# A change to a kernel

A Trainium2 kernel in raw Bass. Each change is traced through the code before it is run; then its result is given, and at the end why.

## The inputs

From the reference program:

~~~python
D_MODEL = 1024
BATCH = 1
SEQ = 256
DEPTH = 2
HEAD_DIM = 64
ROPE_DIM = HEAD_DIM // 4
ROPE_THETA = 500000.0
NORM_EPS = 1e-6
NEG_INF = -1e30
FORCE_SCORE = 1e6
NSA_HEADS = 8
NSA_KV_GROUPS = 2
NSA_HPG = NSA_HEADS // NSA_KV_GROUPS
CMP_LEN = 32
CMP_STRIDE = 16
SLC_BLOCK = 64
SLC_TOPK = 16
WINDOW = 512
FOX_HEADS = 8
Q_BLOCK = 128
SLC_SUB = 32
NSA_Q = NSA_HEADS * HEAD_DIM
NSA_KV = NSA_KV_GROUPS * HEAD_DIM
NSA_GATES = 3 * NSA_HEADS
FOX_W = FOX_HEADS * HEAD_DIM
A_SPLITS = (NSA_Q, NSA_KV, NSA_KV, NSA_KV, NSA_KV, NSA_KV, NSA_KV, NSA_GATES, FOX_W, FOX_W, FOX_W, FOX_HEADS)
IN_A_WIDTH = sum(A_SPLITS)
MIX_A_WIDTH = NSA_Q + FOX_W
GLA_HEADS = 4
GLA_DK = D_MODEL // 2
GLA_DV = D_MODEL
GLA_DK_HEAD = GLA_DK // GLA_HEADS
GLA_DV_HEAD = GLA_DV // GLA_HEADS
GLA_RANK = 16
GLA_TAU = 16.0
GLA_CHUNK = 64
C_SPLITS = (GLA_DK, GLA_DK, GLA_DV, GLA_DV, GLA_RANK)
IN_C_WIDTH = sum(C_SPLITS)
D_FF = ((8 * D_MODEL // 3 + 127) // 128) * 128
N_EXPERTS = 8
TOP_K = 2
~~~

The reference program's inputs, by name, type and shape:

~~~text
x: float32 [1, 256, 1024]
a_norm: float32 [1, 1024]
a_w_in: float32 [1, 1024, 2848]
a_q_norm: float32 [1, 64]
a_k_norm: float32 [1, 64]
a_pe_k: float32 [1, 32, 64]
a_pe_v: float32 [1, 32, 64]
a_cmp_k_w1: float32 [1, 2048, 64]
a_cmp_k_w2: float32 [1, 64, 64]
a_cmp_v_w1: float32 [1, 2048, 64]
a_cmp_v_w2: float32 [1, 64, 64]
a_gate_bias: float32 [1, 24]
a_fox_q_norm: float32 [1, 64]
a_fox_k_norm: float32 [1, 64]
a_fox_f_bias: float32 [1, 8]
a_w_out: float32 [1, 1024, 1024]
f_norm: float32 [1, 1024]
f_w_gate: float32 [1, 1024, 2816]
f_w_up: float32 [1, 1024, 2816]
f_w_down: float32 [1, 2816, 1024]
c_norm: float32 [1, 1024]
c_w_in: float32 [1, 1024, 3088]
c_w_a2: float32 [1, 16, 512]
c_b_a: float32 [1, 512]
c_o_norm: float32 [1, 256]
c_w_out: float32 [1, 1024, 1024]
m_norm: float32 [1, 1024]
m_router: float32 [1, 1024, 8]
m_w_gate: float32 [1, 8, 1024, 2816]
m_w_up: float32 [1, 8, 1024, 2816]
m_w_down: float32 [1, 8, 2816, 1024]
~~~

## The kernel

This version passes the check below. Parts that the changes do not touch are left out, as marked.

~~~python
from contextlib import ExitStack
from itertools import product
import concourse.bass as bass
import numpy as np
from concourse import mybir
F32 = mybir.dt.float32
F32R = mybir.dt.float32r
BF16 = mybir.dt.bfloat16
I32 = mybir.dt.int32
U32 = mybir.dt.uint32
ALU = mybir.AluOpType
ACT = mybir.ActivationFunctionType
AX = mybir.AxisListType
P = 128
SEQ, DM = 256, 1024
NT = SEQ // P
NK = DM // P
HD = 64
NH = 8
NG = 2
NCMP = 15
EPS = 1e-6
NEG = -1e30
DFF = 2816
CH = 256
NCH = DFF // CH
BLK = 512
UB = 4
RAW = 8
SPLIT = 4
NE = 8
# ... lines 32 to 35 left out
GH = 4
# ... lines 37 to 41 left out
U_FFN = U_A_OUT + 2 * NK // UB
CHUNK_UNITS = (NK + 4) // UB
U_C_IN = U_FFN + NCH * CHUNK_UNITS
U_C_OUT = U_C_IN + C_IN_CG * NK // UB
U_MOE = U_C_OUT + 2 * NK // UB
EXP_UNITS = NCH * CHUNK_UNITS
# ... lines 48 to 52 left out
C_ID, C_TRI, C_ONES, C_IOTA, C_LEV = 0, 128, 256, 384, 512
# ... lines 54 to 58 left out
C_REP = C_HMASK + 8
C_FOLD = C_REP + 2 * P
C_TOK = C_FOLD + NE
C_END = C_TOK + NT
# ... lines 63 to 68 left out
R_END = R_PE + 2 * 16
def constants():
# ... lines 71 to 76 left out
    for l in range(NLEV - 1):
        w = 1 << l
        late = i[i // w % 2 == 1]
# ... lines 80 to 102 left out
def masks():
    i = np.arange(P)
    m = np.zeros((P, 512 + P), np.float32)
    late = np.where(i[:, None] >= i[None, :], 0.0, NEG)
# ... lines 107 to 110 left out
def trunk(nc, x_d, w_d, const_d, mask_d, small_d, comp_d, wa2_d, row_d, out_d):
    ctx = ExitStack()
    with ctx:
# ... lines 114 to 124 left out
        hT_hi = sb("hT_hi", [P, NK, SEQ], F32R)
        hT_lo = sb("hT_lo", [P, NK, SEQ], F32R)
        sw = sb("sw", [P, 384], F32R)
        cst = sb("cst", [P, C_END])
        msk_bits = sb("msk_bits", [P, 512 + P], mybir.dt.uint16)
        msk = msk_bits[:, :].bitcast(BF16)
        sml = sb("sml", [P, R_END])
        wa2 = sb("wa2", [32, 512])
        ss = sb("ss", [P, NT])
        rstd = sb("rstd", [P, NT])
# ... lines 135 to 138 left out
        mxi = sb("mxi", [P, 2, 8], U32)
# ... lines 140 to 151 left out
        sw_router = sw[:, 0:128].rearrange("p (k w n) -> p k w n", k=NK, w=2)
# ... lines 153 to 157 left out
        ones = cst[:, C_ONES:C_ONES + P]
        iota = cst[:, C_IOTA:C_IOTA + P]
        mident = msk[:, 512:512 + P]
        bank = [ctx.enter_context(nc.psum_tensor(f"bank{i}", [P, 512], F32)) for i in range(8)]
# ... lines 162 to 229 left out
        hact = sb("hact", [P, 2, CH])
# ... lines 231 to 233 left out
        hng = sb("hng", [P, NT, DM])
        y_hi = sb("y_hi", [P, DM], F32R)
        y_lo = sb("y_lo", [P, DM], F32R)
        disp = sb("disp", [P, NT, P])
# ... lines 238 to 243 left out
        norm_row, zero_row = picks[:, 3, :], picks[0:1, 2, :]
# ... lines 245 to 251 left out
        lg = cf(16).rearrange("p (t n) -> p t n", t=2)
        mx = cf(16).rearrange("p (t n) -> p t n", t=2)
        idf = cf(16).rearrange("p (t n) -> p t n", t=2)
        ee = cf(2)
        w12 = cf(4).rearrange("p (t n) -> p t n", t=2)
        oh = cf(2 * 16).rearrange("p (w t n) -> p w t n", w=2, t=2)
        gate = cf(24).rearrange("p (t n) -> p t n", t=2)
        slot = cf(24).rearrange("p (t n) -> p t n", t=2)
        picked = cf(16).rearrange("p (t n) -> p t n", t=2)
        cur = cf(4).rearrange("p (w t) -> p w t", w=2)
# ... lines 262 to 270 left out
        token_id = cst[:, C_TOK:C_TOK + NT]
        NAMES = """x_in x_in1 ident_in gain_in const_in tile0 late_in w_hi w_lo units_used x_ready ss rstd root_diag roots_psum roots
            hT_psum hT_hi hT sw_hi sw_lo
            dve_chain act_chain pool_chain
            y_hi xg_hi h2_hi m_h2_hi proj kc_psum kc blk hid hid_in tanh gelu cmp2
            cmp2_sb kcmp_ss kcmp_rstd kcmp kcmpT_psum kcmpT vrep vbd head_ss head_rstd head_done gate_z
# ... lines 277 to 283 stand in the diff
        s_loaded = [sem(f"loaded{i}") for i in range(RAW)]
        def turned_before(g):
            return sum(NT * NK if j in GAINED else NT * 2 for j in range(g))
        def gain_col(g, k):
            return R_ON + k % 2 if g == 4 else R_NORM + NK * GAINED[g] + k
        def turned_at(g, t, k):
            return turned_before(g) + (t * NK + k + 1 if g in GAINED else t * 2 + k // 4 + 1)
        def loads_before(slot_, u):
            return len(range(slot_, u, RAW))
        att_units = []
# ... lines 294 to 317 left out
        def _(sp):
# ... lines 319 to 323 left out
            sp.dma_start(cst[:, C_ID:C_ID + P], const_d[:, C_ID:C_ID + P]).then_inc(S["ident_in"], 16)
            sp.dma_start(sml[:, :], small_d[:, :]).then_inc(S["gain_in"], 16)
# ... lines 326 to 328 left out
            sp.dma_start(cst[:, C_ID + P:C_END], const_d[:, C_ID + P:C_END]).then_inc(S["const_in"], 16)
            fetch(2)
            for dst, src in ((arena[:, scr0:scr0 + 2176], comp_d[:, :]), (msk_bits[:, :], mask_d[:, :]),
                             (wa2[:, :], wa2_d[:, :])):
                sp.dma_start(dst, src).then_inc(S["late_in"], 16)
# ... lines 334 to 351 left out
            sp.wait_ge(S["route"], 1)
# ... lines 353 to 368 left out
        def _(pool):
            chain = [0]
            def link(ins):
                chain[0] += 1
                ins.then_inc(S["pool_chain"], 1)
                pool.wait_ge(S["pool_chain"], chain[0])
# ... lines 375 to 396 left out
            pool.wait_ge(S["mixed"], NT * GH)
            nc.gpsimd.dma_start(norm_row, row_d[:, :]).then_inc(S["norm_row"], 16)
            norm(3)
            pool.wait_ge(S["hng"], NT)
            for t in range(NT):
                nc.gpsimd.dma_start(tokens_d[t * P:(t + 1) * P, :], hng[:, t, :]).then_inc(S["tokens_out"], 16)
# ... lines 403 to 408 left out
            def fetch_rows(n):
                pool.wait_ge(S["xg_psum"], 2 * (n - 1))
# ... lines 411 to 427 left out
        def _(pe):
            mm = nc.tensor.matmul
            def mm3(out_, a_hi, a_lo, b_hi, b_lo, start, stop):
# ... lines 431 to 438 stand in the diff
                        last = nc.tensor.transpose(bank[TURN_BANKS[g][t][half]][:, j * P:(j + 1) * P],
                                                   src[:, t, k * P:(k + 1) * P], ident)
                    last.then_inc(S["hT_psum"], 1)
            def turned_k(g, t, k):
                if g in GAINED or k % 4 == 0:
                    pe.wait_ge(S["hT"], turned_at(g, t, k))
            def keep_busy(n, b):
                for _ in range(n):
                    mm(bank[b][:, :], mident, msk[:, 0:512], start=True, stop=True)
            def small_products(g, parts, dst):
                for k in range(NK):
                    turned_k(g, 1, k)
                    w = parts[:, k, :, :].rearrange("p w n -> p (w n)")
                    mm(dst, w, hT_hi[:, k, :], start=(k == 0), stop=False)
                    last = mm(dst, w, hT_lo[:, k, :], start=False, stop=(k == NK - 1))
                return last
# ... lines 455 to 457 left out
            def group(u0, cg, banks, width=BLK):
                for k in range(NK):
                    b = cg * NK + k
                    if b % UB == 0:
                        pe.wait_ge(S["w_lo"], u0 + b // UB + 1)
                    w_h, w_l = block_at(u0, b)
                    for t in range(NT):
                        last = mm3(bank[banks[t]][:, 0:width], hT_hi[:, k, t * P:(t + 1) * P],
                                   hT_lo[:, k, t * P:(t + 1) * P], w_h[:, 0:width], w_l[:, 0:width],
# ... lines 467 to 478 stand in the diff
                            pe.wait_ge(S["w_lo"], u0 + b // UB + 1)
                        w_h, w_l = block_at(u0, b)
                        last = mm3(bank[banks[t]][:, :], hT_hi[:, k, t * P:(t + 1) * P],
                                   hT_lo[:, k, t * P:(t + 1) * P], w_h, w_l, k == 0, k == NK - 1)
                        if t == NT - 1 and b % UB == UB - 1:
                            last.then_inc(S["units_used"], 1)
                    if t == 0:
                        last.then_inc(S["tile0"], 1)
            pe.wait_ge(S["ident_in"], 16)
            transposes(x, 0, 0, lambda half: pe.wait_ge(S["x_in"], 16))
            def in_group(cg):
                if cg >= 2:
                    pe.wait_ge(S["proj"], 2 * (cg - 1))
# ... lines 492 to 597 left out
            def turn(u):
# ... lines 599 to 760 left out
            def group_with(u0, cg, banks, middle):
                for k in range(NK):
                    b = cg * NK + k
                    if b % UB == 0:
                        pe.wait_ge(S["w_lo"], u0 + b // UB + 1)
# ... lines 766 to 792 left out
            mix_values(1)
            by_tile(U_C_IN, 5, (2, 3), None, (1, 4),
# ... lines 795 to 826 stand in the diff
                for j in range(4):
                    c = slice((half * 4 + j) * P, (half * 4 + j + 1) * P)
                    last = nc.tensor.transpose(bank[b][:, j * P:(j + 1) * P], hn[:, rows, c], ident)
                last.then_inc(S["xg_psum"], 1)
# ... lines 831 to 839 left out
            def expert(e, base, par, fresh=False, drain=False, second=False):
                def split_unit(pos):
                    pe.wait_ge(S["w_lo"], e * EXP_UNITS + (U_MOE + pos + 1))
# ... lines 843 to 859 left out
                def m_down(c):
# ... lines 861 to 865 left out
                    for a in range(2):
# ... lines 867 to 870 left out
                                       first and j == 0, final and j == 1)
                        if c == NCH - 1 and a == 0:
# ... lines 873 to 879 stand in the diff
                    for half in range(2):
                        if c == 0:
                            pe.wait_ge(S["xg"], e * 2 + half + 1)
# ... lines 883 to 885 left out
                    if fresh and not drain and c == 3:
                        pe.wait_ge(S["ranks"], 1)
                        for i, (w, t) in enumerate(product(range(2), range(NT))):
                            last = mm(bank[6][:, 0:NE], at_rank[:, i, :], ids[:, w, t, :], start=(i == 0), stop=(i == 3))
# ... lines 890 to 896 stand in the diff
                            last = mm(bank[6][:, 2 * P:2 * P + 1], disp[:, t, :], cur[:, 1, t:t + 1],
                                      start=(t == 0), stop=(t == NT - 1))
# ... lines 899 to 905 left out
                if drain:
                    m_hidden_T(NCH - 1)
                    m_down(NCH - 2)
                    m_down(NCH - 1)
# ... lines 910 to 916 stand in the diff
            with pe.Fori(NE, NE + OVER_ROUNDS) as e:
                with pe.If(n_over > e - NE):
                    expert(e, U_END, 0, fresh=True, drain=True, second=True)
        @block.scalar
        def _(act):
            A = nc.scalar.activation
            def norm(n, t):
                if n == 0:
                    act.wait_ge(S[("x_in", "x_in1")[t]], 16)
                elif n == 2:
                    act.wait_ge(S["x_ready"], 4 + 2 * (t + 1))
                else:
                    act.wait_ge(S["x_ready"], (0, 0, 0, 8)[n] + 3 + t)
                A(hn[:, t, :], x[:, t, :], ACT.Square, accum_out=ss[:, t:t + 1]).then_inc(S["ss"], 1)
            def split(u):
                act.wait_ge(s_loaded[u % RAW], 16 * (u // RAW + 1))
                if u >= SPLIT:
                    act.wait_ge(S["units_used"], u - SPLIT + 1)
                nc.scalar.copy(whi[:, u % SPLIT, :, :], raw[:, u % RAW, :, :]).then_inc(S["w_hi"], 1)
            def turned(g, t):
                cols = slice(t * P, (t + 1) * P)
                for half in range(2):
                    src = bank[TURN_BANKS[g][t][half]]
                    act.wait_ge(S["hT_psum"], 4 * g + 2 * t + half + 1)
                    if g not in GAINED:
                        nc.scalar.copy(hT_hi[:, half * 4:half * 4 + 4, cols],
                                       src[:, :].rearrange("p (k n) -> p k n", k=4)).then_inc(S["hT_hi"], 1)
                        continue
                    for j in range(4):
                        k = half * 4 + j
                        gc = gain_col(g, k)
                        A(hT_hi[:, k, cols], src[:, j * P:(j + 1) * P], ACT.Copy, scale=sml[:, gc:gc + 1])\
                          .then_inc(S["hT_hi"], 1)
# ... lines 950 to 958 left out
            for parts, src in small_weights:
                nc.scalar.copy(parts[:, :, 0, :], src).then_inc(S["sw_hi"], 1)
            act.wait_ge(S["rstd"], 1)
            for cg in range(A_IN_CG):
                split(2 * cg + 4)
                w = FRONT_WIDTH.get(cg, BLK)
                act.wait_ge(S["units_used"], 2 * (cg + 1))
# ... lines 966 to 970 left out
                if cg == 2:
                    act.wait_ge(S["hid_in"], 1)
                    A(gel[0:HD, 1, 0:60], gel[0:HD, 2, 0:60], ACT.Tanh, scale=0.7978845608028654).then_inc(S["tanh"], 1)
                    act.wait_ge(S["gate_z"], 1)
                    A(gat, gat, ACT.Exp, scale=-1.0).then_inc(S["gate_e"], 1)
                    act.wait_ge(S["fox_z"], 1)
                    A(fz[:, 2, :], fz[:, 1, :], ACT.Exp, scale=-1.0).then_inc(S["act_chain"], 1)
# ... lines 978 to 992 left out
            for u in range(AU):
# ... lines 994 to 998 left out
                for j in range(n):
                    last = A(pbuf[:, u % 2, j * kw:(j + 1) * kw], bank[SCORE_BANKS[u % 3]][:, j * kw:(j + 1) * kw], ACT.Exp,
                             scale=HD ** -0.5, bias=negm[:, seq_of(u), h0 + j:h0 + j + 1],
# ... lines 1002 to 1043 left out
            for h in range(GH):
                A(gz.rearrange("p (t h n) -> p t h n", t=NT, h=GH)[:, :, h, :],
                  bank[4 + h // 2][:, h % 2 * SEQ:(h % 2 + 1) * SEQ].rearrange("p (t n) -> p t n", t=NT),
                  ACT.Identity, bias=sml[:, R_BA + h:R_BA + h + 1]).then_inc(S["zb"], 1)
            act.wait_ge(S["zb"], GH)
            A(ge, gz, ACT.Abs).then_inc(S["absz"], 1)
            act.wait_ge(S["absz"], 1)
            A(ge, ge, ACT.Exp, scale=-1.0).then_inc(S["act_chain"], 1)
            act.wait_ge(S["act_chain"], 2)
            A(ge, ge, ACT.Ln, bias=1.0).then_inc(S["soft"], 1)
            split(U_C_IN + 4)
            act.wait_ge(S["logd"], 1)
            A(ga, gz, ACT.Exp, scale=1.0 / 16.0).then_inc(S["decay"], 1)
            split(U_C_IN + 5)
            split(U_C_IN + 6)
            def vr(cg, only=None):
                half = cg % 2
                for t in range(NT) if only is None else (only,):
                    if cg == 5 and t == 0:
                        act.wait_ge(S["tile0"], 4)
                    else:
                        act.wait_ge(S["units_used"], U_C_IN + 2 * (cg + 1))
                    dst = (gv if cg < 4 else gr)[:, t, half * BLK:(half + 1) * BLK]
                    b = bank[(0, 2, 0, 2)[cg - 2] + t]
                    A(dst, b[:, :], ACT.Copy if cg < 4 else ACT.Silu, scale=rstd[:, t:t + 1]).then_inc(S["gla_vr"], 1)
            def level_copy(l):
# ... lines 1070 to 1075 left out
                nc.scalar.copy(block_of(level_k(l), l - 1, 1), block_of(level_k(l - 1), l - 1, 1))                  .then_inc(S["lev_copy"], 1)
            def far_copy():
# ... lines 1078 to 1081 left out
                nc.scalar.copy(block_of(kfar, NLEV - 1, 1), block_of(level_k(NLEV - 1)[:, 0:512], NLEV - 1, 1))                  .then_inc(S["lev_copy"], 1)
# ... lines 1083 to 1101 left out
            split(U_C_IN + 10)
            level_copy(6)
            far_copy()
            split(U_C_IN + 11)
            vr(4)
            act.wait_ge(S["lev_psum"], NLEV + 3)
            nc.scalar.copy(far, bank[LEVEL_BANKS[NLEV]][:, :]).then_inc(S["far_sb"], 1)
# ... lines 1109 to 1117 stand in the diff
            split(U_C_OUT + 3)
# ... lines 1119 to 1133 stand in the diff
                               bank[(3, 7)[half]][:, :].rearrange("p (k n) -> p k n", k=4)).then_inc(S["xg_hi"], 1)
            def store_sums(e):
                act.wait_ge(S["units_used"], U_MOE + (e + 1) * EXP_UNITS)
                if e:
                    act.wait_ge(S["y_stored"], 16 * e)
                for half in range(2):
                    nc.scalar.copy(ybuf[:, half * BLK:(half + 1) * BLK], bank[4 + half][:, :]).then_inc(S["y_out"], 1)
# ... lines 1141 to 1148 left out
            def expert(e, base, par, loads, fresh=False, drain=False, second=False):
                def split_unit(pos):
# ... lines 1151 to 1156 left out
                    nc.scalar.copy(whi[:, u % SPLIT, :, :], raw[:, u % RAW, :, :]).then_inc(S["w_hi"], 1)
                def hidden_turned(c):
                    act.wait_ge(S["m_h2T_psum"], e * NCH + (c + 1))
                    nc.scalar.copy(h2_hi[:, (par + c) % 2, :], bank[2][:, 0:CH]).then_inc(S["m_h2_hi"], 1)
# ... lines 1161 to 1165 left out
                for c in range(NCH):
# ... lines 1167 to 1169 left out
                    act.wait_ge(S["units_used"], e * EXP_UNITS + (U_MOE + pos_g(c, 1, fresh) + 1))
                    A(sg[:, (par + c) % 2, :], bank[(par + c) % 2][:, 0:CH], ACT.Silu).then_inc(S["m_silu"], 1)
# ... lines 1172 to 1174 left out
                    if drain and c == TURN:
                        act.wait_ge(S["combT_psum"], e - NE + 2)
                        nc.scalar.copy(gslot[:, :], bank[6][:, 2 * P:2 * P + 1])
                        nc.scalar.copy(combT[:, :, :], bank[6][:, 0:2 * P].rearrange("p (t n) -> p t n", t=NT))\
                          .then_inc(S["combT"], 1)
                    if not drain and c in (GATHER + 2, GATHER + 3):
                        fetched(e + 1, 1 - par, c - GATHER - 2)
                    if c >= 2 or not fresh:
                        split_unit(pos_d(c - 2, drain) + SPLIT)
# ... lines 1184 to 1191 stand in the diff
            act.wait_ge(S["route"], 1)
            n_over = act.value_load(ovi[0:1, 0:1], min_val=0, max_val=OVER_ROUNDS)
            with act.Fori(NE, NE + OVER_ROUNDS) as e:
# ... lines 1195 to 1197 left out
        def _(dve):
            V = nc.vector
            chain = [0]
            def link(ins):
                chain[0] += 1
                ins.then_inc(S["dve_chain"], 1)
                dve.wait_ge(S["dve_chain"], chain[0])
# ... lines 1205 to 1209 left out
            def split(u):
                dve.wait_ge(S["w_hi"], u + 1)
                V.tensor_tensor(low[:, u % RAW, :, :], raw[:, u % RAW, :, :], whi[:, u % SPLIT, :, :].bitcast(F32),
                                ALU.subtract).then_inc(S["w_lo"], 1)
            def turned(g, t):
                cols = slice(t * P, (t + 1) * P)
                for half in range(2):
                    src = bank[TURN_BANKS[g][t][half]]
                    if g not in GAINED:
                        at = (slice(None), slice(half * 4, half * 4 + 4), cols)
                        dve.wait_ge(S["hT_hi"], turned_at(g, t, half * 4))
                        V.tensor_tensor(hT_lo[at], src[:, :].rearrange("p (k n) -> p k n", k=4),
                                        hT_hi[at].bitcast(F32), ALU.subtract).then_inc(S["hT"], 1)
                        continue
                    dve.wait_ge(S["hT_hi"], turned_at(g, t, half * 4 + 3))
                    for j in range(4):
                        k = half * 4 + j
                        gc = gain_col(g, k)
# ... lines 1228 to 1230 left out
            def residual(u0, cg, t, banks, tiles):
                if t == 0:
                    dve.wait_ge(S["tile0"], tiles)
                else:
                    dve.wait_ge(S["units_used"], u0 + 2 * (cg + 1))
                xs = x[:, t, cg * BLK:(cg + 1) * BLK]
                V.tensor_tensor(xs, xs, bank[banks[cg][t]][:, :], ALU.add).then_inc(S["x_ready"], 1)
# ... lines 1238 to 1270 left out
            for v in range(2):
                dve.wait_ge(S["kc_psum"], v + 1)
                src = bank[v][0:HD, :].rearrange("p (g n) -> p g n", g=NG)
# ... lines 1274 to 1461 left out
                    V.tensor_tensor(xs, xs, bank[4 + 2 * t + half][:, :], ALU.add).then_inc(S["x_ready"], 1)
# ... lines 1463 to 1520 left out
            def take(l):
# ... lines 1522 to 1525 left out
                src = bank[LEVEL_BANKS[l]][:, :].rearrange("p (m b w) -> p m b w", m=NT * GH, w=w)
                if l == NLEV - 1:
                    V.tensor_copy(dst[0:64], src[0:64]).then_inc(S["lev_taken"], 1)
                    return
                mask = cst[:, C_LEV + 64 * l:C_LEV + 64 * (l + 1)].bitcast(U32).rearrange("p (b w) -> p b w", w=w)
                V.copy_predicated(dst, bc(mask, 1, NT * GH), src).then_inc(S["lev_taken"], 1)
            def mixed(t, heads_):
                dve.wait_ge(S["gla_rstd"], t + 1)
                for h in heads_:
# ... lines 1535 to 1537 left out
                    V.scalar_tensor_tensor(gm[:, t, h * 256:(h + 1) * 256], b[:, i % 2 * 256:(i % 2 + 1) * 256],
                                           ors[:, i:i + 1], gr[:, t, h * 256:(h + 1) * 256], ALU.mult, ALU.mult)                     .then_inc(S["mixed"], 1)
# ... lines 1540 to 1555 left out
            split(U_C_IN + 10)
            take(5)
            level_up(6)
            level_up(7)
            split(U_C_IN + 11)
            take(6)
# ... lines 1562 to 1570 stand in the diff
            residual(U_C_OUT, 0, 0, C_OUT_BANKS, 5)
            split(U_C_OUT + 3)
            residual(U_C_OUT, 0, 1, C_OUT_BANKS, 5)
            split(U_MOE)
# ... lines 1575 to 1602 stand in the diff
                link(V.reciprocal(w12[:, :, 0], w12[:, :, 0]))
                link(V.tensor_tensor(w12[:, :, 1], w12[:, :, 0], ee, ALU.mult))
                link(V.memset(gate[:, :, :], 0.0))
                for t in range(NT):
# ... lines 1607 to 1615 stand in the diff
                R = OVER_ROUNDS
                link(V.tensor_tensor_scan(over[:, 1, :], ones[:, 0:8], over[:, 0, :], 0.0, ALU.mult, ALU.add))
                V.tensor_copy(ovf[:, 0:1], over[:, 1, 7:8])
                link(V.tensor_tensor(osel, bc(over[:, 1, :], 1, R), bc(iota[:, 1:R + 1], 2, NE), ALU.is_equal))
                link(V.tensor_tensor(osel, osel, bc(over[:, 0, :], 1, R), ALU.mult))
                for col in (slot, gate):
                    link(V.tensor_tensor(ovt, bc(col[:, :, 0:NE], 2, R), bc(osel, 1, NT), ALU.mult))
                    link(V.tensor_reduce(col[:, :, NE:NE + R], ovt, AX.X, ALU.add))
                link(V.tensor_scalar(slot[:, :, NE:NE + R], slot[:, :, NE:NE + R], -float(CAP), None, ALU.add))
# ... lines 1625 to 1637 stand in the diff
            def ranks():
                link(V.tensor_tensor(spot, oh, bc(slot[:, :, 0:NE], 1, 2), ALU.mult))
                link(V.tensor_reduce(four(rank_of), spot, AX.X, ALU.add))
                for i in range(4):
                    V.tensor_scalar(at_rank[:, i, :], iota, rank_of[:, i:i + 1], None, ALU.is_equal)
                V.tensor_tensor(ids, oh, bc(bc(token_id, 1, 2), 3, NE), ALU.mult).then_inc(S["ranks"], 1)
            def positions():
# ... lines 1645 to 1650 left out
                V.tensor_scalar(sums_at, pos, float(Y_NONE), None, ALU.add).then_inc(S["sums_at"], 1)
                link(V.tensor_tensor(four(w_kept), four(kept), w12.rearrange("p t w -> p w t"), ALU.mult))
            def combine(w, t):
                i = 2 * w + t
                dve.wait_ge(S["picks_in"], 64)
                dve.wait_ge(S["x_ready"], X_MOE + i)
                V.scalar_tensor_tensor(x[:, t, :], picks[:, i, :], w_kept[:, i:i + 1], x[:, t, :], ALU.mult, ALU.add)\
# ... lines 1658 to 1666 stand in the diff
                    ys = slice(half * BLK, (half + 1) * BLK)
                    V.scalar_tensor_tensor(y_lo[:, ys], bank[4 + half][:, :], gslot[:, 0:1], y_hi[:, ys].bitcast(F32),
                                           ALU.mult, ALU.subtract).then_inc(S["ysb"], 1)
            def scattered(kth):
                for i in range(4):
# ... lines 1672 to 1674 left out
                    V.tensor_tensor(xs, xs, bank[DRAIN_BANKS[i]][:, :], ALU.add).then_inc(S["x_ready"], 1)
            def expert(e, base, par, fresh=False, drain=False, second=False):
                def split_unit(pos):
# ... lines 1678 to 1680 left out
                    dve.wait_ge(S["w_hi"], e * EXP_UNITS + (U_MOE + pos + 1))
                    V.tensor_tensor(low[:, u % RAW, :, :], raw[:, u % RAW, :, :],
                                    whi[:, u % SPLIT, :, :].bitcast(F32), ALU.subtract).then_inc(S["w_lo"], 1)
                def hidden_lower(c):
                    dve.wait_ge(S["m_h2_hi"], e * NCH + (c + 1))
                    V.tensor_tensor(h2_lo[:, (par + c) % 2, :], bank[2][:, 0:CH],
                                    h2_hi[:, (par + c) % 2, :].bitcast(F32), ALU.subtract).then_inc(S["m_h2T"], 1)
# ... lines 1688 to 1693 left out
                for c in range(NCH):
                    split_unit(pos_g(c, 0, fresh) + SPLIT)
                    dve.wait_ge(S["m_silu"], e * NCH + (c + 1))
                    V.tensor_tensor(hact[:, (par + c) % 2, :], sg[:, (par + c) % 2, :],
                                    bank[(par + c) % 2][:, CH:2 * CH], ALU.mult).then_inc(S["m_hact"], 1)
                    split_unit(pos_g(c, 1, fresh) + SPLIT)
                    if c or not fresh:
                        hidden_lower(c - 1)
# ... lines 1702 to 1707 stand in the diff
                        if c == GATHER:
                            overflow()
                        if c == NCH - 2:
                            positions()
                        if c == TURN + 1:
                            dve.wait_ge(S["xg_psum"], 2)
                            prepare(NE - 1, 1)
                    if drain and not fresh and c in (6, 7, 8, 9):
                        combine((c - 6) // 2, c % 2)
                    if not drain and c in (GATHER + 2, GATHER + 3):
                        fetched_lower(e + 1, 1 - par, c - GATHER - 2)
                    if c >= 2 or not fresh:
                        split_unit(pos_d(c - 2, drain) + SPLIT)
                if drain:
# ... lines 1722 to 1734 stand in the diff
            n_over = dve.value_load(ovi[0:1, 0:1], min_val=0, max_val=OVER_ROUNDS)
            with dve.Fori(NE, NE + OVER_ROUNDS) as e:
                with dve.If(n_over > e - NE):
                    expert(e, U_END, 0, fresh=True, drain=True, second=True)
def pack_blocks(w):
    rows, cols = w.shape
# ... lines 1741 to 1757 left out
def layout(inp):
# ... lines 1759 to 1773 left out
    for e in range(NE):
        blocks = pack_ffn(a(inp["m_w_gate"])[0, e], a(inp["m_w_up"])[0, e], a(inp["m_w_down"])[0, e])
        units = blocks.reshape(NCH, CHUNK_UNITS, UB, P, BLK).transpose(0, 1, 3, 2, 4).reshape(NCH, CHUNK_UNITS, P, -1)
        at = U_MOE + e * EXP_UNITS
# ... lines 1778 to 1780 left out
    for at, name in ((R_QN, "a_q_norm"), (R_KN, "a_k_norm"), (R_FQ, "a_fox_q_norm"), (R_FK, "a_fox_k_norm"),
                     (R_GB, "a_gate_bias"), (R_FB, "a_fox_f_bias")):
# ... lines 1783 to 1796 left out
    return {"x": a(inp["x"])[0], "weights": stream, "constants": constants(), "masks": masks(), "small": small,
            "compress": comp, "w_a2": np.tile(a(inp["c_w_a2"])[0], (2, 1)),
            "norm_row": np.tile(a(inp["m_norm"])[0], (P, 1))}
ARENA = 15616
GAINED = {0: 0, 2: 1, 3: 2, 4: None, 5: 3}
TURN_BANKS = {0: ((0, 1), (2, 3)), 1: ((0, 1), (2, 3)), 2: ((2, 3), (4, 5)), 3: ((0, 1), (2, 3)),
              4: ((0, 1), (2, 3)), 5: ((0, 1), (2, 3))}
A_OUT_BANKS, C_OUT_BANKS = ((4, 5), (6, 7)), ((6, 4), (7, 5))
LEVEL_BANKS = (6, 7, 4, 5, 6, 7, 4, 5)
# ... lines 1806 to 1811 stand in the diff
    nc = bacc.Bacc("TRN2", target_bir_lowering=False, num_devices=1)
    arrays = {k: np.ascontiguousarray(v) for k, v in layout(inputs).items()}
    d = {k: nc.dram_tensor("in_" + k, v.shape, mybir.dt.from_np(v.dtype), kind="ExternalInput").ap()
         for k, v in arrays.items()}
    out = nc.dram_tensor("out", (SEQ, DM), F32, kind="ExternalOutput").ap()
    trunk(nc, d["x"], d["weights"], d["constants"], d["masks"], d["small"], d["compress"], d["w_a2"],
          d["norm_row"], out)
    r = run_bass_kernel_spmd(nc, [{"in_" + k: v for k, v in arrays.items()}], core_ids=[0])
    return r.results[0]["out"].reshape(1, SEQ, DM)
~~~

## The check

Each version is built for the chip and then run in the instruction-level simulator with its race detector on. The run must end, and the outputs must be finite and agree with the reference within bounds. A version can fail by a data race, a semaphore race, a deadlock, NaN or inf, wrong values, a read of memory that it has not written, or a refusal by the build. The simulator fills memory that was never written with NaN and refuses most reads of bytes that still belong to an earlier tile.

## Change 1, to the kernel above

~~~diff
--- before.py
+++ after.py
@@ -277,7 +277,7 @@
             gate_e fox_z fox_l fox_lf cum aug headT_psum headT foxT_psum foxT cmp_s cmp_d cmp_e cmp_p
             cmp_pT_psum cmp_pT cmp_o scores rowmax probs probsT_psum probsT pv o_done gu silu hact h2T_psum
             h2T a1 a1_sb z zb absz soft logd decay gla_qk gla_vr lev lev_copy lev_psum lev_taken far_sb gla_o gla_ss
-            gla_rstd mixed first_rows logitsT_psum logitsT logits gap gap_exp picked rank count route disp
+            gla_rstd mixed first_rows logits rows_hi gap gap_exp picked rank count route disp
             combT_psum combT xg_psum xg cur m_silu m_hact m_h2T_psum m_h2T ysb scat out
             norm_row zeroed zero_out hng tokens_out ranks table slot_token rows_even rows_odd y_out y_stored sums_at picks_in first_half""".split()
         S = {n: sem(n) for n in NAMES}
@@ -431,8 +431,8 @@
                 mm(out_, a_hi, b_hi, start=start, stop=False)
                 mm(out_, a_hi, b_lo, start=False, stop=False)
                 return mm(out_, a_lo, b_hi, start=False, stop=stop)
-            def transposes(src, g, t, ready):
-                for half in range(2):
+            def transposes(src, g, t, ready, halves=(0, 1)):
+                for half in halves:
                     ready(half)
                     for j in range(4):
                         k = half * 4 + j
@@ -467,12 +467,14 @@
                                    k == 0, k == NK - 1)
                     if b % UB == UB - 1:
                         last.then_inc(S["units_used"], 1)
-            def by_tile(u0, cg, banks, turn=None, hook_at=None, hook=None):
+            def by_tile(u0, cg, banks, turn=None, hook_at=None, hook=None, late_at=None, late=None):
                 for t in range(NT):
                     for k in range(NK):
                         b = cg * NK + k
                         if (t, k) == hook_at:
                             hook()
+                        if (t, k) == late_at:
+                            late()
                         if turn is not None:
                             turned_k(turn, t, k)
                         if t == 0 and b % UB == 0:
@@ -795,32 +797,41 @@
                     lambda: transposes(gm, 4, 0, lambda half: pe.wait_ge(S["mixed"], 2 * (half + 1))))
             by_tile(U_C_OUT, 0, C_OUT_BANKS[0], 4, (0, 4),
                     lambda: transposes(gm, 4, 1, lambda half: pe.wait_ge(S["mixed"], GH + 2 * (half + 1))))
+            def tokens_ready(half):
+                pe.wait_ge(S["x_ready"], 8 + 2 + 2 * half)
+            def logits(t, chunks):
+                for k in chunks:
+                    turned_k(5, t, k)
+                    w = sw_router[:, k, :, :].rearrange("p w n -> p (w n)")
+                    at = slice(t * P, (t + 1) * P)
+                    mm(bank[LOGIT_BANKS[t]][:, 0:2 * NE], hT_hi[:, k, at], w, start=(k == 0), stop=False)
+                    last = mm(bank[LOGIT_BANKS[t]][:, 0:2 * NE], hT_lo[:, k, at], w, start=False, stop=(k == NK - 1))
+                if k == NK - 1:
+                    last.then_inc(S["logits"], 1)
             by_tile(U_C_OUT, 1, C_OUT_BANKS[1], None, (1, 2),
-                    lambda: transposes(x, 5, 0, lambda half: pe.wait_ge(S["x_ready"], 8 + 1 + 2 * half)))
-            transposes(x, 5, 1, lambda half: pe.wait_ge(S["x_ready"], 8 + 2 + 2 * half))
-            keep_busy(3, 5)
-            small_products(5, sw_router, bank[4][0:16, 0:SEQ]).then_inc(S["logitsT_psum"], 1)
-            keep_busy(3, 5)
-            pe.wait_ge(S["logitsT"], 1)
-            for t in range(NT):
-                last = mm(bank[4][:, SEQ + t * 8:SEQ + t * 8 + 8], hact[0:16, 0, t * P:(t + 1) * P],
-                          cst[0:16, C_FOLD:C_FOLD + NE], start=True, stop=True)
-            last.then_inc(S["logits"], 1)
-            keep_busy(12, 5)
+                    lambda: transposes(x, 5, 0, lambda half: pe.wait_ge(S["x_ready"], 8 + 1 + 2 * half)),
+                    (1, 6), lambda: transposes(x, 5, 1, tokens_ready, (0,)))
+            logits(0, range(0, 4))
+            transposes(x, 5, 1, tokens_ready, (1,))
+            logits(0, range(4, NK))
+            logits(1, range(NK))
+            keep_busy(4, 5)
             pe.wait_ge(S["picked"], 1)
             mm(bank[1][:, 0:8], tri, picked[:, 0, :], start=True, stop=True)
             mm(bank[1][:, 8:16], ones, picked[:, 0, :], start=True, stop=False)
+            mm(bank[2][:, 0:8], ones, picked[:, 0, :], start=True, stop=False)
+            pe.wait_ge(S["picked"], 2)
             mm(bank[1][:, 8:16], tri, picked[:, 1, :], start=False, stop=True).then_inc(S["rank"], 1)
-            mm(bank[2][:, 0:8], ones, picked[:, 0, :], start=True, stop=False)
             mm(bank[2][:, 0:8], ones, picked[:, 1, :], start=False, stop=True).then_inc(S["count"], 1)
-            def dispatch(k):
-                pe.wait_ge(S["hng"], NT)
+            def dispatch(k, rows):
+                if rows is hng:
+                    pe.wait_ge(S["hng"], NT)
                 pe.wait_ge(S["disp"], k + 1)
                 for half in range(2):
                     for j in range(4):
                         c = slice((half * 4 + j) * P, (half * 4 + j + 1) * P)
                         for t in range(NT):
-                            last = mm(bank[(3, 7)[half]][:, j * P:(j + 1) * P], hng[:, t, c], disp[:, t, :],
+                            last = mm(bank[(3, 7)[half]][:, j * P:(j + 1) * P], rows[:, t, c], disp[:, t, :],
                                       start=(t == 0), stop=(t == NT - 1))
                     last.then_inc(S["xg_psum"], 1)
             def turn_rows(half, rows, b):
@@ -873,7 +884,7 @@
                             last.then_inc(S["first_half"], 1)
                     last.then_inc(S["units_used"], 1)
                 if second:
-                    dispatch(e - NE + 2)
+                    dispatch(e - NE + 2, hng)
                 for c in range(NCH):
                     if c >= 2 or not fresh:
                         pe.wait_ge(S["m_hact"], e * NCH + (c - 1))
@@ -890,7 +901,7 @@
                         last.then_inc(S["table"], 1)
                     if drain and c == TURN:
                         pe.wait_ge(S["disp"], e - NE + 3)
-                        pe.wait_ge(S["cur"], (e - NE + 2) * 2 + 2)
+                        pe.wait_ge(S["cur"], (e - NE + 2) * 2)
                         for t in range(NT):
                             nc.tensor.transpose(bank[6][:, t * P:(t + 1) * P], disp[:, t, :], ident)
                         for t in range(NT):
@@ -910,7 +921,7 @@
                     pe.wait_ge(S["combT"], e - NE + 2)
                     scatter(e - NE + 1)
             keep_busy(4, 5)
-            dispatch(0)
+            dispatch(0, x)
             for e in range(NE):
                 expert(e, U_MOE + e * EXP_UNITS, e % 2, fresh=(e == 0), drain=(e == NE - 1))
             n_over = pe.value_load(ovi[0:1, 0:1], min_val=0, max_val=OVER_ROUNDS)
@@ -1109,9 +1120,9 @@
             split(U_C_IN + 12)
             square_sums(0)
             square_sums(1)
+            split(U_C_IN + 13)
             vr(5, 0)
             turned(4, 0)
-            split(U_C_IN + 13)
             vr(5, 1)
             turned(4, 1)
             split(U_C_OUT + 2)
@@ -1119,15 +1130,17 @@
             split(U_MOE)
             turned(5, 0)
             norm(3, 0)
-            split(U_MOE + 1)
             turned(5, 1)
             norm(3, 1)
-            act.wait_ge(S["logitsT_psum"], 1)
-            nc.scalar.copy(hact[0:16, 0, :], bank[4][0:16, 0:SEQ]).then_inc(S["logitsT"], 1)
+            split(U_MOE + 1)
             split(U_MOE + 2)
-            split(U_MOE + 3)
-            act.wait_ge(S["gap"], 1)
-            A(ee, ee, ACT.Exp).then_inc(S["gap_exp"], 1)
+            def first_rows(half):
+                act.wait_ge(S["xg_psum"], half + 1)
+                for j in range(4):
+                    k = half * 4 + j
+                    gc = gain_col(5, k)
+                    A(hT_hi[:, k, 0:P], bank[(3, 7)[half]][:, j * P:(j + 1) * P], ACT.Copy, scale=sml[:, gc:gc + 1])\
+                     .then_inc(S["rows_hi"], 1)
             def fetched(n, par, half):
                 act.wait_ge(S["xg_psum"], n * 2 + half + 1)
                 nc.scalar.copy(hT_hi[:, half * 4:half * 4 + 4, par * P:(par + 1) * P],
@@ -1184,8 +1197,11 @@
                 if drain:
                     hidden_turned(NCH - 1)
                     final_sums(e - NE + 1, (e + 1) * EXP_UNITS + U_MOE)
-            for half in range(2):
-                fetched(0, 0, half)
+            first_rows(0)
+            first_rows(1)
+            split(U_MOE + 3)
+            act.wait_ge(S["gap"], 1)
+            A(ee, ee, ACT.Exp).then_inc(S["gap_exp"], 1)
             for e in range(NE):
                 first = U_MOE + e * EXP_UNITS
                 expert(e, first, e % 2, lambda pos: 16 * ((first + pos) // RAW + 1), fresh=(e == 0), drain=(e == NE - 1))
@@ -1562,9 +1578,9 @@
             split(U_C_IN + 12)
             mixed(0, (0, 1))
             mixed(0, (2, 3))
+            split(U_C_IN + 13)
             turned(4, 0)
             mixed(1, (0, 1))
-            split(U_C_IN + 13)
             mixed(1, (2, 3))
             turned(4, 1)
             split(U_C_OUT + 2)
@@ -1575,28 +1591,23 @@
             residual(U_C_OUT, 1, 0, C_OUT_BANKS, 6)
             turned(5, 0)
             residual(U_C_OUT, 1, 1, C_OUT_BANKS, 6)
-            split(U_MOE + 1)
+            link(V.memset(slot[:, :, :], -1.0))
             turned(5, 1)
-            dve.wait_ge(S["rstd"], 4)
+            def pick(t):
+                dve.wait_ge(S["logits"], t + 1)
+                link(V.tensor_reduce(lg[:, t, :], bank[LOGIT_BANKS[t]][:, 0:2 * NE].rearrange("p (w n) -> p n w", w=2),
+                                     AX.X, ALU.add))
+                link(V.max(mx[:, t, :], lg[:, t, :]))
+                link(V.max_index(mxi[:, t, :], mx[:, t, :], lg[:, t, :]))
+                link(V.tensor_copy(idf[:, t, :], mxi[:, t, :]))
+                V.tensor_scalar(oh[:, 0, t, :], iota[:, 0:8], idf[:, t, 0:1], None, ALU.is_equal)
+                link(V.tensor_scalar(oh[:, 1, t, :], iota[:, 0:8], idf[:, t, 1:2], None, ALU.is_equal))
+                V.tensor_tensor(picked[:, t, :], oh[:, 0, t, :], oh[:, 1, t, :], ALU.add).then_inc(S["picked"], 1)
             def normed(t):
                 V.scalar_tensor_tensor(hng[:, t, :], x[:, t, :], rstd[:, t:t + 1], norm_row, ALU.mult, ALU.mult)\
                  .then_inc(S["hng"], 1)
-            dve.wait_ge(S["norm_row"], 16)
-            normed(0)
-            dve.wait_ge(S["logits"], 1)
-            for t in range(NT):
-                link(V.tensor_scalar(lg[:, t, :], bank[4][:, SEQ + 8 * t:SEQ + 8 * t + 8], rstd[:, t:t + 1], None,
-                                     ALU.mult))
-            for t in range(NT):
-                link(V.max(mx[:, t, :], lg[:, t, :]))
-                link(V.max_index(mxi[:, t, :], mx[:, t, :], lg[:, t, :]))
-            link(V.tensor_copy(idf, mxi[:, :, :]))
-            V.tensor_tensor(ee, mx[:, :, 1], mx[:, :, 0], ALU.subtract).then_inc(S["gap"], 1)
-            for t in range(NT):
-                for w in range(2):
-                    V.tensor_scalar(oh[:, w, t, :], iota[:, 0:8], idf[:, t, w:w + 1], None, ALU.is_equal)
-            link(V.memset(slot[:, :, :], -1.0))
-            V.tensor_tensor(picked, oh[:, 0, :, :], oh[:, 1, :, :], ALU.add).then_inc(S["picked"], 1)
+            pick(0)
+            pick(1)
             def gates():
                 dve.wait_ge(S["gap_exp"], 1)
                 link(V.tensor_scalar(w12[:, :, 0], ee, 1.0, None, ALU.add))
@@ -1607,9 +1618,8 @@
                     link(V.tensor_scalar(gate[:, t, 0:8], oh[:, 0, t, :], w12[:, t, 0:1], None, ALU.mult))
                     link(V.scalar_tensor_tensor(gate[:, t, 0:8], oh[:, 1, t, :], w12[:, t, 1:2], gate[:, t, 0:8],
                                                 ALU.mult, ALU.add))
-            normed(1)
             dve.wait_ge(S["rank"], 1)
-            dve.wait_ge(S["picked"], 1)
+            dve.wait_ge(S["picked"], 2)
             link(V.tensor_tensor(slot[:, :, 0:8], bank[1][:, 0:16].rearrange("p (t n) -> p t n", t=NT), picked, ALU.mult))
             link(V.tensor_scalar(slot[:, :, 0:8], slot[:, :, 0:8], -1.0, None, ALU.add))
             def overflow():
@@ -1625,13 +1635,18 @@
                 link(V.tensor_tensor(osel, osel, bc(iota[:, 0:NE], 1, R), ALU.mult))
                 link(V.tensor_reduce(ovf[:, 1:1 + R], osel, AX.X, ALU.add))
                 V.tensor_copy(ovi[:, :], ovf[0:1, :]).then_inc(S["route"], 1)
-            def prepare(col, k, before_gates=None):
+            def prepare_first():
+                dve.wait_ge(S["rstd"], 4)
+                V.tensor_scalar(disp[:, 0, :], iota, slot[:, 0, 0:1], rstd[:, 0:1], ALU.is_equal, ALU.mult)
+                V.tensor_scalar(disp[:, 1, :], iota, slot[:, 1, 0:1], rstd[:, 1:2], ALU.is_equal, ALU.mult)\
+                 .then_inc(S["disp"], 1)
+                link(V.tensor_tensor(ee, mx[:, :, 1], mx[:, :, 0], ALU.subtract))
+                V.tensor_tensor(ee, ee, rstd[:, :], ALU.mult).then_inc(S["gap"], 1)
+            def prepare(col, k):
                 V.tensor_copy(cur[:, 0, :].unsqueeze(2), slot[:, :, bass.ds(col, 1)]).then_inc(S["cur"], 1)
-                dve.wait_ge(S["cur"], k * 2 + 1)
+                dve.wait_ge(S["cur"], k * 2 - 1)
                 V.tensor_scalar(disp[:, 0, :], iota, cur[:, 0, 0:1], None, ALU.is_equal)
                 V.tensor_scalar(disp[:, 1, :], iota, cur[:, 0, 1:2], None, ALU.is_equal).then_inc(S["disp"], 1)
-                if before_gates is not None:
-                    before_gates()
                 V.tensor_copy(cur[:, 1, :].unsqueeze(2), gate[:, :, bass.ds(col, 1)]).then_inc(S["cur"], 1)
             def four(a_):
                 return a_.rearrange("p (w t) -> p w t", w=2)
@@ -1658,9 +1673,17 @@
                  .then_inc(S["x_ready"], 1)
             def fetched_lower(n, par, half):
                 at = (slice(None), slice(half * 4, half * 4 + 4), slice(par * P, (par + 1) * P))
-                dve.wait_ge(S["xg_hi"], n * 2 + half + 1)
+                dve.wait_ge(S["xg_hi"], n * 2 + half - 1)
                 V.tensor_tensor(hT_lo[at], bank[(3, 7)[half]][:, :].rearrange("p (k n) -> p k n", k=4),
                                 hT_hi[at].bitcast(F32), ALU.subtract).then_inc(S["xg"], 1)
+            def first_lower(half):
+                for j in range(4):
+                    k = half * 4 + j
+                    gc = gain_col(5, k)
+                    dve.wait_ge(S["rows_hi"], k + 1)
+                    last = V.scalar_tensor_tensor(hT_lo[:, k, 0:P], bank[(3, 7)[half]][:, j * P:(j + 1) * P],
+                                                  sml[:, gc:gc + 1], hT_hi[:, k, 0:P].bitcast(F32), ALU.mult, ALU.subtract)
+                last.then_inc(S["xg"], 1)
             def sums_lower(kth):
                 for half in range(2):
                     dve.wait_ge(S["y_hi"], kth * 2 + half + 1)
@@ -1702,6 +1725,8 @@
                     if fresh and not drain:
                         if c == 2:
                             ranks()
+                        if c == 5:
+                            gates()
                         if c == 4:
                             dve.wait_ge(S["table"], 1)
                             V.tensor_copy(slot_token, bank[6][:, 0:NE]).then_inc(S["slot_token"], 1)
@@ -1722,13 +1747,17 @@
                     hidden_lower(NCH - 1)
                     sums_lower(e - NE + 1)
                     scattered(e - NE + 1)
-            prepare(0, 0, gates)
-            for half in range(2):
-                fetched_lower(0, 0, half)
+            prepare_first()
+            split(U_MOE + 1)
+            first_lower(0)
+            dve.wait_ge(S["norm_row"], 16)
+            normed(0)
+            first_lower(1)
+            split(U_MOE + 2)
+            split(U_MOE + 3)
+            normed(1)
             dve.wait_ge(S["count"], 1)
             link(V.tensor_scalar(over[:, 0, :], bank[2][:, 0:8], float(CAP), None, ALU.is_gt))
-            split(U_MOE + 2)
-            split(U_MOE + 3)
             for e in range(NE):
                 expert(e, U_MOE + e * EXP_UNITS, e % 2, fresh=(e == 0), drain=(e == NE - 1))
             dve.wait_ge(S["route"], 1)
@@ -1806,6 +1835,7 @@
 DRAIN_BANKS = (6, 7, 0, 1)
 GLA_BANKS = (6, 7, 4, 5)
 SCORE_BANKS = (0, 1, 6)
+LOGIT_BANKS = (6, 4)
 def kernel(**inputs):
     import concourse.bacc as bacc
     from concourse.bass_utils import run_bass_kernel_spmd
~~~

### Trace

1. Hunks in order.
- NAMES: `logitsT_psum`, `logitsT` dropped, `rows_hi` added; `xg_hi` stays.
- `transposes` gains `halves`; `by_tile` gains a second hook.
- PE router: `logits` into banks 6 and 4, columns 0:16; tile 1 transposes split over banks 2, 3; `picked` counts to 2; banks 1, 2 matmuls reordered.
- `dispatch(k, rows)`; `dispatch(0, x)`; PE `cur` wait lowered by 2.
- ACT: `split(U_C_IN + 13)` earlier; `first_rows` replaces `fetched(0, ...)`; `split(U_MOE + 1..3)` and the Exp move.
- DVE: `split(U_C_IN + 13)` earlier; `pick`; `prepare_first`; `cur` and `xg_hi` waits lowered by 2; `first_lower`; `gates()` at c == 5; `normed` and `split(U_MOE + 1)` later.
- `LOGIT_BANKS = (6, 4)`.

2. `x_ready` numbering. DVE order is residual (0,0), (0,1), (1,0), (1,1), giving 9, 10, 11, 12. Tile 0 waits 9 and 11, tile 1 waits 10 and 12, as before. The late hook at (1,6) needs only 10, which rests on `units_used` of group 0, issued earlier by PE. Half 1 needs 12, which follows the end of group 1; PE waits for it after `logits(0, range(0, 4))`, which needs `hT` from `turned(5, 0)`, run on DVE before residual (1,1). No cycle here.

3. Logit banks. `C_OUT_BANKS = ((6, 4), (7, 5))`: bank 6 is read by residual (0,0), value 9, and bank 4 by residual (0,1), value 10; PE has waited on both before `logits`. The bank 6 group is interrupted by transposes into bank 3 only. `pick(0)` reads bank 6 after `logits` 1 while PE writes bank 4, a different bank. `keep_busy(4, 5)` writes bank 5 after the wait for 12. Shapes: lhsT [128,128], rhs [128,16], both float32r, output [128,16]. The rearrange `p (w n) -> p n w` sums hi and lo parts. Missing rstd is a positive row scale, so the top two indices hold.

4. Banks 1 and 2. The `ones` matmul into bank 2 now follows `picked` 1 only. Bank 2 held tile 1 half 0; `logits(1)` waited `hT` for every k (g = 5 is in GAINED), so ACT and DVE reads are complete. In bank 1, the `start=True` at columns 8:16 comes after the finished 0:8 group, as before. The groups are sound.

5. `pick`. The first `oh` write has no increment; the second is linked and the add follows the wait, one DVE instruction later. The memset of `slot` is linked. `picked` 2 is awaited before `slot` is formed.

6. `cur` counts. Old `prepare(0, 0)` gave 2 increments; `prepare_first` gives none. `prepare(NE - 1, 1)` increments to 1 and waits 1·2−1 = 1, then to 2. PE at e = 7: (7−8+2)·2 = 2. At e = 8: k = 2 waits 3, PE waits 4. `disp`: 1 from `prepare_first`, `dispatch(0)` waits 1. All agree.

7. `xg_hi`. ACT no longer calls `fetched(0, ...)`, so `fetched(1, 1, 0)` gives 1; `fetched_lower(1, 1, 0)` waits 2+0−1 = 1, half 1 waits 2; n = 7 half 1 waits 14 = 7·2. `xg` still gets 2 from `first_lower`, for PE's e·2+half+1. Consistent.

8. `first_rows` against `first_lower`: can ACT and DVE touch one bank together? ACT, half 0, issues four activations reading `bank[3][:, j*P:(j+1)*P]`, j = 0..3, each `.then_inc(S["rows_hi"], 1)`. DVE runs `dve.wait_ge(S["rows_hi"], k + 1)` per j. For j = 0 it waits 1 and reads bank 3 columns 0:128 on all 128 partitions. At that moment ACT has finished only j = 0; its reads of columns 128:256, 256:384, 384:512 wait on nothing from DVE. The same holds for j = 1, 2, and for bank 7 with k = 4, 5, 6 (waits 5, 6, 7 while ACT goes to 8). The Trainium skill, "PSUM — Partial Sum Buffer", states that a ScalarE read and a VectorE read in one bank and quadrant collide even on disjoint columns, with wrong data read, and that guarding goes by bank. The existing `turned` guards exactly this: `dve.wait_ge(S["hT_hi"], turned_at(g, t, half * 4 + 3))` waits for all four ACT reads before DVE's first. `first_lower` lacks that: DVE's j = 0 read and ACT's j = 1..3 reads of bank 3 are unordered on every schedule. This is a PSUM bank conflict.

9. Is that point reached without deadlock? ACT `split(U_MOE + 1)` and `(U_MOE + 2)` need `units_used` ≥ U_MOE−2 and U_MOE−1, both given by the end of C_OUT. `first_rows` needs `xg_psum` from `dispatch(0, x)`, which needs `disp`, which needs `rstd` 4 from pool's `norm(3)` after ACT's `norm(3, 1)`; its body is left out. DVE `split(U_MOE + 1)` finds `w_hi` given. `split(U_C_IN + 13)` on ACT needs `units_used` U_C_IN+10, the value `vr(4)` already waited on. The path is open.

10. `dispatch(0, x)` ordering and values. x is final at 12, which PE awaited. Bank 3's earlier readers closed in step 4; bank 7's reader is residual (1,0), value 11. `disp` carries rstd of the token on its partition, and the gain is applied per feature partition in `first_rows`, so the product equals hng. ACT overwrites `hT_hi[:, k, 0:P]` after `xg_psum`, incremented by a matmul issued after the `logits` matmuls; the Trainium skill, "TensorE: Matmul & The Clock Gate", says matmuls complete in program order. `sml` is read by ACT and DVE only.

11. `ee` and `gates`. The subtract is linked, the multiply increments `gap`, ACT waits `gap` then increments `gap_exp`, `gates` waits it at c == 5. Its readers are `overflow()` at c == GATHER, `positions()` at c == 9 and `prepare(NE - 1, 1)` at TURN+1. GATHER and TURN are defined in lines left out, so whether 5 precedes them is not settled here; any fault there falls inside expert 0, later than step 8.

12. `normed` moves later; pool waits `hng` NT before the token store, and PE waits it for `hng` dispatches. DVE's bank 2 read after `count` precedes `split_unit` increments of expert 0 but PE's first later write of bank 2 is in lines left out.

13. Weighing. Counts of `cur`, `xg_hi`, `picked`, `xg` and `disp` agree, and no deadlock appears before the first expert. The unordered ACT and DVE reads of bank 3 in step 8 exist on every schedule and come before anything touching `gates`. The forecast is a failure by PSUM bank conflict at `first_lower(0)`.

Verdict before the run: it fails with a data race (chance of passing: 12 in 100).

### Result

The version failed with a data race.

~~~text
PsumBankConflict: PSUM bank conflict (core 0): DVE READ(bank3) and the earlier Activation READ(bank3) both use PSUM bank 3, partitions 0-31, and nothing orders them: the earlier instruction is Activation instruction #327 and engine DVE is only synchronized with Activation instructions through #324.
Prior Instruction I-8849 : ACT Activation out=[dt.float32r@hT_hi_set+768:[[2048, 128], [1, 128]]] in=[dt.float32@bank3_set+384:[[512, 128], [1, 128]], 0, dt.float32@sml_set+317:[[550, 128], [1, 1]], 0] func=ActivationFunctionType.Copy  update:S[rows_hi]++1
Current Instruction I-11173 : DVE TensorScalarPtr wait:S[rows_hi]>=1 out=[dt.float32r@hT_lo_set:[[2048, 128], [1, 128]]] in=[dt.float32@bank3_set:[[512, 128], [1, 128]], dt.float32@sml_set+314:[[550, 128], [1, 1]], dt.float32@hT_hi_set:[[2048, 128], [1, 128]]] op0=AluOpType.mult reverse0=False op1=AluOpType.subtract reverse1=False apply_transpose=False is_tensor_scalar_addr=False is_scalar_tensor_tensor=True is_tensor_tensor_scan=False negate_second_output=False 
~~~

## Trying a fix

Step 8 found this. DVE `I-11173` waits `rows_hi` >= 1 and reads `bank3` at column 0 (j = 0); ACT `I-8849`, #327, reads `bank3_set+384` (j = 3), while DVE is synchronized only through #324. The wait must cover all four reads of a half, as in `turned`; `bank7` has the same slip.

~~~diff
--- before.py
+++ after.py
@@ -1678,8 +1678,8 @@
                                 hT_hi[at].bitcast(F32), ALU.subtract).then_inc(S["xg"], 1)
             def first_lower(half):
+                dve.wait_ge(S["rows_hi"], half * 4 + 4)
                 for j in range(4):
                     k = half * 4 + j
                     gc = gain_col(5, k)
-                    dve.wait_ge(S["rows_hi"], k + 1)
                     last = V.scalar_tensor_tensor(hT_lo[:, k, 0:P], bank[(3, 7)[half]][:, j * P:(j + 1) * P],
                                                   sml[:, gc:gc + 1], hT_hi[:, k, 0:P].bitcast(F32), ALU.mult, ALU.subtract)
~~~

Half 0 now waits for 4 and half 1 for 8, exactly the increments that `first_rows` gives, so each bank has one reader at a time. ACT waits on nothing from DVE between its two halves, so no cycle arises. What remains is whatever the first fault hid: `gates()` at c == 5 against the unprinted value of `GATHER`, the earlier `slot` memset, and reuse of banks 1 and 2 in expert 0. The printed orders there appear sound. Chance of passing: 82 in 100.

The patched version passed the check.

The pass confirms that waiting for 4 and 8 orders all of ACT's reads in banks 3 and 7 before DVE's. The patch cures the fault and mends both halves; it was not run on a chip. It gives up the slice-by-slice overlap of `first_lower` with `first_rows` inside a half, which one bank per half cannot allow. DVE's half 0 may still run beside ACT's half 1. The moved `gates()` and `slot` memset passed only together with the rest.

## Why change 1 failed

The rule comes from the Trainium skill, "PSUM — Partial Sum Buffer": two engines must be ordered per bank and quadrant, read against read and disjoint columns included. Before the change, `fetched_lower(0, 0, half)` waited on `xg_hi`, which ACT's single copy of the whole bank raised.

A chip would be harmed too whenever the two reads overlap in time, which nothing in the code prevents: by that page, overlapping reads raise `PSUM_COLLISION` and mostly return wrong data (not run on a chip).

The trace in hindsight. The forecast was right. Step 8 decided it, with the real cause, and it holds.

Left-out lines carried step 9 (pool's `norm(3)` giving `rstd` 4), step 11 (GATHER and TURN against `gates()` at c == 5) and step 12 (the later bank 2 write). Step 10's "`sml` is read by ACT and DVE only" cannot be checked against the omitted code. The patched version keeps `gates()` at c == 5, the `cur` and `xg_hi` counts and the bank 2 read unchanged, and its pass settles those doubts for the simulator only. The trace named no second fault, and the run showed none.

To carry over. When two engines work on one PSUM bank slice by slice behind a per-slice semaphore, check each access of one engine against every access that the other makes to that bank in the same quadrant, reads included. Each such pair must be ordered one way or the other, not only the pair that shares a slice.
